# A change to a kernel

A Trainium2 kernel in raw Bass. Each change is traced through the code before it is run; then its result is given, and at the end why.

## The reference

~~~python
import math
import jax, jax.numpy as jnp
from jax import lax
import numpy as np
D_MODEL = 1024
BATCH = 1
SEQ = 1024
DEPTH = 1
N_MEM = 256
HEAD_DIM = 64
N_DIL_HEADS = 8
N_FOX_HEADS = 8
DIL_WIDTH = N_DIL_HEADS * HEAD_DIM
FOX_WIDTH = N_FOX_HEADS * HEAD_DIM
MIX_WIDTH = DIL_WIDTH + FOX_WIDTH
IN_WIDTH = 3 * DIL_WIDTH + 3 * FOX_WIDTH + N_FOX_HEADS
DIL_CONFIGS = ((128, 1), (512, 4), (2048, 16))
BLOCK = 128
N_XATTN_HEADS = 4
XATTN_HEAD_DIM = D_MODEL // N_XATTN_HEADS
D_FF = 4 * D_MODEL
EPS = 1e-6
NEG = -1e30
kernel_name = "hybrid_dilated_fox_block"
def _rmsnorm(x, g):
    x32 = x.astype(jnp.float32)
    y = x32 * lax.rsqrt(jnp.mean(x32 * x32, axis=-1, keepdims=True) + EPS) * g.astype(jnp.float32)
    return y.astype(x.dtype)
def _alibi_slopes(n):
    return 2.0 ** (-(jnp.arange(1, n + 1, dtype=jnp.float32) * (8.0 / n)))
def _dilated_branch(q, k, v, slopes, window, dilation):
    B, S, H, Dh = q.shape
    span = dilation * BLOCK
    s_pad = -(-S // span) * span
    pad = ((0, 0), (0, s_pad - S), (0, 0), (0, 0))
    q, k, v = (jnp.pad(a, pad) for a in (q, k, v))
    L = s_pad // dilation
    nb = L // BLOCK
    def to_res(a):
        return a.reshape(B, L, dilation, H, Dh).transpose(0, 2, 1, 3, 4).reshape(B, dilation, nb, BLOCK, H, Dh)
    def with_prev(a):
        prev = jnp.pad(a, ((0, 0), (0, 0), (1, 0), (0, 0), (0, 0), (0, 0)))[:, :, :-1]
        return jnp.concatenate([prev, a], axis=3)
    qr = to_res(q)
    kb = with_prev(to_res(k))
    vb = with_prev(to_res(v))
    steps = window // dilation
    qi = jnp.arange(BLOCK)[:, None]
    kj = jnp.arange(2 * BLOCK)[None, :]
    delta = qi + BLOCK - kj
    blk = jnp.arange(nb)[:, None, None]
    valid = (delta >= 0) & (delta <= steps) & ((blk > 0) | (kj >= BLOCK))
    dist = (delta * dilation).astype(jnp.float32)
    bias = jnp.where(valid[:, None], -slopes[None, :, None, None] * dist[None, None], NEG)
    scale = 1.0 / math.sqrt(Dh)
    s = jnp.einsum('brnqhd,brnkhd->brnhqk', qr, kb).astype(jnp.float32) * scale + bias[None, None]
    lse = jax.nn.logsumexp(s, axis=-1)
    p = jnp.exp(s - lse[..., None])
    o = jnp.einsum('brnhqk,brnkhd->brnqhd', p, vb.astype(jnp.float32))
    o = o.reshape(B, dilation, L, H, Dh).transpose(0, 2, 1, 3, 4).reshape(B, s_pad, H, Dh)[:, :S]
    lse = lse.transpose(0, 1, 2, 4, 3).reshape(B, dilation, L, H).transpose(0, 2, 1, 3).reshape(B, s_pad, H)[:, :S]
    return o, lse
def _dilated_attention(q, k, v):
    slopes = _alibi_slopes(q.shape[2])
    outs, lses = [], []
    for window, dilation in DIL_CONFIGS:
        o, lse = _dilated_branch(q, k, v, slopes, window, dilation)
        outs.append(o)
        lses.append(lse)
    w = jax.nn.softmax(jnp.stack(lses, axis=0), axis=0)
    o = jnp.sum(w[..., None] * jnp.stack(outs, axis=0), axis=0)
    return o.astype(q.dtype)
def _forgetting_attention(q, k, v, log_f):
    B, S, H, Dh = q.shape
    nb = S // BLOCK
    c = jnp.cumsum(log_f, axis=1).transpose(0, 2, 1)
    qb = q.reshape(B, nb, BLOCK, H, Dh).transpose(1, 0, 2, 3, 4)
    cq = c.reshape(B, H, nb, BLOCK).transpose(2, 0, 1, 3)
    kpos = jnp.arange(S)
    scale = 1.0 / math.sqrt(Dh)
    def one_block(args):
        qblk, cblk, n = args
        s = jnp.einsum('bqhd,bkhd->bhqk', qblk, k).astype(jnp.float32) * scale
        s = s + (cblk[..., :, None] - c[:, :, None, :])
        qpos = n * BLOCK + jnp.arange(BLOCK)
        s = jnp.where((kpos[None, :] <= qpos[:, None])[None, None], s, NEG)
        p = jax.nn.softmax(s, axis=-1)
        return jnp.einsum('bhqk,bkhd->bqhd', p.astype(v.dtype), v)
    o = lax.map(one_block, (qb, cq, jnp.arange(nb)))
    return o.transpose(1, 0, 2, 3, 4).reshape(B, S, H, Dh)
def _hybrid_mixer(h, w_in, b_forget, w_out):
    B, S, _ = h.shape
    z = h @ w_in
    o0 = 3 * DIL_WIDTH
    o1 = o0 + 3 * FOX_WIDTH
    qa, ka, va = jnp.split(z[..., :o0], 3, axis=-1)
    qf, kf, vf = jnp.split(z[..., o0:o1], 3, axis=-1)
    gate = z[..., o1:]
    shp_a = (B, S, N_DIL_HEADS, HEAD_DIM)
    shp_f = (B, S, N_FOX_HEADS, HEAD_DIM)
    ya = _dilated_attention(qa.reshape(shp_a), ka.reshape(shp_a), va.reshape(shp_a))
    log_f = jax.nn.log_sigmoid(gate.astype(jnp.float32) + b_forget.astype(jnp.float32))
    yf = _forgetting_attention(qf.reshape(shp_f), kf.reshape(shp_f), vf.reshape(shp_f), log_f)
    y = jnp.concatenate([ya.reshape(B, S, DIL_WIDTH), yf.reshape(B, S, FOX_WIDTH).astype(ya.dtype)], axis=-1)
    return y @ w_out
def _cross_attention(h, m, w_xq, w_xk, w_xv, w_xo):
    B, S, _ = h.shape
    M = m.shape[1]
    q = (h @ w_xq).reshape(B, S, N_XATTN_HEADS, XATTN_HEAD_DIM)
    k = (m @ w_xk).reshape(B, M, N_XATTN_HEADS, XATTN_HEAD_DIM)
    v = (m @ w_xv).reshape(B, M, N_XATTN_HEADS, XATTN_HEAD_DIM)
    s = jnp.einsum('bqhd,bkhd->bhqk', q, k).astype(jnp.float32) / math.sqrt(XATTN_HEAD_DIM)
    p = jax.nn.softmax(s, axis=-1)
    o = jnp.einsum('bhqk,bkhd->bqhd', p.astype(v.dtype), v).reshape(B, S, N_XATTN_HEADS * XATTN_HEAD_DIM)
    return o @ w_xo
def _sq_relu_mlp(h, w_up, w_down):
    a = jax.nn.relu(h @ w_up)
    return (a * a) @ w_down
def setup_inputs(seed: int = 0) -> dict:
    key = jax.random.key(seed)
    ks = jax.random.split(key, 16)
    f32 = jnp.float32
    def w(k, shape):
        return jax.random.normal(k, shape, f32) * shape[0] ** -0.5
    def gain(k):
        return 1.0 + 0.05 * jax.random.normal(k, (D_MODEL,), f32)
    return {
        "x": jax.random.normal(ks[0], (BATCH, SEQ, D_MODEL), f32),
        "mem": jax.random.normal(ks[1], (BATCH, N_MEM, D_MODEL), f32),
        "g_mix": gain(ks[2]),
        "w_in": w(ks[3], (D_MODEL, IN_WIDTH)),
        "b_forget": 0.1 * jax.random.normal(ks[4], (N_FOX_HEADS,), f32),
        "w_out": w(ks[5], (MIX_WIDTH, D_MODEL)),
        "g_xattn": gain(ks[6]),
        "g_mem": gain(ks[7]),
        "w_xq": w(ks[8], (D_MODEL, N_XATTN_HEADS * XATTN_HEAD_DIM)),
        "w_xk": w(ks[9], (D_MODEL, N_XATTN_HEADS * XATTN_HEAD_DIM)),
        "w_xv": w(ks[10], (D_MODEL, N_XATTN_HEADS * XATTN_HEAD_DIM)),
        "w_xo": w(ks[11], (N_XATTN_HEADS * XATTN_HEAD_DIM, D_MODEL)),
        "g_mlp": gain(ks[12]),
        "w_up": w(ks[13], (D_MODEL, D_FF)),
        "w_down": w(ks[14], (D_FF, D_MODEL)),
        "g_final": gain(ks[15]),
    }
def reference(x, mem, g_mix, w_in, b_forget, w_out, g_xattn, g_mem, w_xq, w_xk, w_xv, w_xo,
              g_mlp, w_up, w_down, g_final):
    m = _rmsnorm(mem, g_mem)
    for _ in range(DEPTH):
        x = x + _hybrid_mixer(_rmsnorm(x, g_mix), w_in, b_forget, w_out)
        x = x + _cross_attention(_rmsnorm(x, g_xattn), m, w_xq, w_xk, w_xv, w_xo)
        x = x + _sq_relu_mlp(_rmsnorm(x, g_mlp), w_up, w_down)
    return _rmsnorm(x, g_final)
_drawn_inputs = setup_inputs
def setup_inputs(seed=0):
    import zlib
    import numpy as np
    out = dict(_drawn_inputs(seed))
    spreads = {}
    factors = {'b_forget': 2.707, 'g_xattn': 8.0, 'g_mem': 7.854, 'g_mlp': 6.335}
    for name, (base, spread) in spreads.items():
        noise = np.random.default_rng([zlib.crc32(name.encode()), seed]).standard_normal(out[name].shape)
        drawn = base * np.exp(spread * noise) if base else spread * noise
        out[name] = __import__('jax').numpy.asarray(drawn.astype(out[name].dtype))
    for name, factor in factors.items():
        out[name] = (out[name] * factor).astype(out[name].dtype)
    return out
~~~

## The kernel

This version passes the check below. Parts that the changes do not touch are left out, as marked.

~~~python
import math
from contextlib import ExitStack
import numpy as np
import concourse.bass as bass
from concourse import mybir
P = 128
T = 1024
D = 1024
KT = D // P
TT = T // P
HALF = 512
N_MEM = 256
MT = N_MEM // P
HEAD = 64
PAIRS = 8
STEPS = 16
# ... lines 17 to 28 left out
PRODUCTS = 3 * KT
# ... lines 30 to 32 left out
def gaps():
    room = []
    for u in range(STEPS):
        n, n1 = KEY_BLOCKS[u], KEY_BLOCKS[(u + 1) % STEPS]
        first = 1.0 + 0.1 * n
        room += [first, max(0.2, 2.5 + 0.25 * n1 - 0.1 * n - first)]
    return room
def pair_steps(has_next):
# ... lines 41 to 47 stand in the diff
        order.append(("T", u))
        if u in VT_STEPS and has_next:
            order.append(("VT", VT_STEPS.index(u)))
        if u == 0:
            order.append(("last", len(PAIR_TILES) - 1))
        for part in range(2):
            upto = round(total * sum(room[:2 * u + part + 1]) / sum(room))
            while done < upto:
                j, r0 = divmod(done, PRODUCTS)
                r1 = min(PRODUCTS, r0 + upto - done)
                order.append(("G", j, r0, r1))
# ... lines 59 to 64 stand in the diff
X_STEPS = [("S", 0), ("S", 1), ("N", 0), ("S", 2), ("N", 1), ("Q",), ("N", 2),
           ("T", 0), ("T", 1), ("S", 3), ("S", 4), ("N", 3),
           ("T", 2), ("O", 0, 0), ("N", 4), ("S", 5),
           ("T", 3), ("O", 0, 1), ("N", 5), ("S", 6),
           ("T", 4), ("O", 1, 0), ("N", 6), ("S", 7),
# ... lines 70 to 75 stand in the diff
    f32, f32r = mybir.dt.float32, mybir.dt.float32r
    ALU, ACT, AX = mybir.AluOpType, mybir.ActivationFunctionType, mybir.AxisListType
    x_t = x[0].rearrange("(t p) d -> t p d", p=P)
    out_t = out[0].rearrange("(t p) d -> t p d", p=P)
    mem_t = mem[0].rearrange("(t p) d -> t p d", p=P)
# ... lines 81 to 84 left out
    bias_rows = nc.dram_tensor("bias_rows", (2 * PAIRS, 8, T), f32).ap()
# ... lines 86 to 88 left out
    act_hi = at("act_hi", [P, KT, T], f32r, 0)
    act_lo = at("act_lo", [P, KT, T], f32r, 32)
    X = at("X", [P, TT, D], f32, 64)
    ident = at("ident", [P, P], f32, 96)
# ... lines 93 to 107 left out
    w_hi = [at(f"w_hi{i}", [P, 1024], f32r, kb) for i, kb in enumerate(slot_kb)]
    w_lo = [at(f"w_lo{i}", [P, 1024], f32r, kb + 4) for i, kb in enumerate(slot_kb)]
# ... lines 110 to 131 left out
    c_hn = [at(f"c_hn{i}", [P, D], f32, 174 + 4 * i) for i in range(2)]
    c_gain = at("c_gain", [P, D], f32, 182)
    x_hn = [at(f"x_hn{i}", [P, D], f32, kb) for i, kb in enumerate((186, 202))]
    x_gain = at("x_gain", [P, D], f32, 198)
    m_gain = at("m_gain", [P, D], f32, 186)
    m_in = at("m_in", [P, D], f32, 130)
# ... lines 138 to 148 left out
    f_hn = [at(f"f_hn{i}", [P, D], f32, 106 + 4 * i) for i in range(2)]
    f_gain = at("f_gain", [P, D], f32, 114)
    with ExitStack() as ctx:
        def sem(name):
            return ctx.enter_context(nc.semaphore(name))
        psS = [ctx.enter_context(nc.psum_tensor(f"psS{i}", [P, 1024], f32)) for i in range(2)]
        psG = [ctx.enter_context(nc.psum_tensor(f"psG{i}", [P, HALF], f32)) for i in range(2)]
        psO = ctx.enter_context(nc.psum_tensor("psO", [P, 2, HALF], f32))
        psX = [psS[0][:], psS[1][:], psO[:].rearrange("p a n -> p (a n)")]
        consts_loaded = sem("consts_loaded")
        b_loaded = sem("b_loaded")
# ... lines 160 to 165 stand in the diff
        gate_zeroed = sem("gate_zeroed")
        gate_loaded = sem("gate_loaded")
        gate_hi_done = sem("gate_hi_done")
        gate_lo_done = sem("gate_lo_done")
# ... lines 170 to 175 left out
        lo_done = sem("lo_done")
        tile_done = sem("tile_done")
        tile_out = sem("tile_out")
# ... lines 179 to 188 left out
        pT_done = sem("pT_done")
        pv_done = sem("pv_done")
        o_out = sem("o_out")
        yt_done = sem("yt_done")
        y_hi = sem("y_hi")
        y_lo = sem("y_lo")
# ... lines 195 to 215 left out
        B_TILES = PRO_TILES + 7 * len(PAIR_TILES)
# ... lines 217 to 223 left out
        B_BLOCKS = 3 * PAIRS
        def body_tile(p, j):
            return p * len(PAIR_TILES) + (PRO_TILES + j + 1)
        def pair_slot(par, chunk):
            return (3 * (1 - par) + chunk) % 2
        OUT_SLOTS = (3, 4, 5, 6, 0, 1, 2, 7)
# ... lines 230 to 236 stand in the diff
                return i, (1, 2, 3, 4, 1, 5, 2, 6)[m]
            return m % 2, m // 2 + (3 if m % 2 == 0 else -1)
        N_M, N_C, N_X, N_F = TT, TT + MT, 2 * TT + MT, 3 * TT + MT
        C_OUT, C_XK, C_XV, C_XQ, C_XO, C_MLP = 0, 8, 16, 24, 32, 40
        G_OUT = B_TILES
        G_XK = G_OUT + 2 * TT
        G_XV = G_XK + KT
        G_XQ = G_XV + 2 * KT
        G_PV = G_XQ + 2 * KT
# ... lines 246 to 251 stand in the diff
            return w[:, :, c:c + P]
        @block.sync
        def _(sp):
            def gain(i, dst, g):
                sp.dma_start(dst[:], g.rearrange("(a d) -> a d", a=1).to_broadcast([P, D])).then_inc(gain_loaded[i], 16)
            def raw_pair(p, j, col=None):
                src = w_in_k[:, :, bass.ds(col, P)] if col is not None else pair_cols(w_in_k, p, j)
                if not isinstance(p, int) or 3 * p + j:
                    sp.wait_ge(lo_done, p * 3 + j)
                    sp.sem_inc(raw_gate, 1)
                sp.dma_start(raw[0][:].rearrange("p (k n) -> p k n", n=P), src).then_inc(rawB, 16)
# ... lines 263 to 267 left out
            def raw_block(m, i, src, shape):
                sp.wait_ge(lo_done, m + (B_BLOCKS - 1))
                sp.dma_start(shape(raw[i]), src).then_inc(rawC[i], 16)
            for t in range(TT):
                if t == 1:
                    gain(0, a_gain, g_mix)
                    sp.dma_start(ident[:], ident_c).then_inc(consts_loaded, 16)
                sp.dma_start(X[:, t, :], x_t[t]).then_inc(x_loaded[t], 16)
# ... lines 276 to 313 left out
            def two_rows(w, half, i):
                return w[:, 2 * i:2 * i + 2, half * HALF:(half + 1) * HALF]
            def rows(r):
                return r[:].rearrange("p (k n) -> p k n", n=HALF)
            def cols(r):
                return r[:].rearrange("p (k n) -> p k n", n=P)
            def out_block(m):
                if m == 4:
                    sp.wait_ge(pv_done, PAIRS * STEPS)
                else:
# ... lines 324 to 339 stand in the diff
            for first, w in ((C_XK, w_xk_k), (C_XV, w_xv_k), (C_XQ, w_xq_k)):
                with sp.Fori(0, 4) as c:
                    for i in range(2):
                        raw_block(c * 2 + (first + i), i, w[:, :, bass.ds(c * 256 + i * P, P)], cols)
            for m in range(8):
                raw_block(C_XO + m, m % 2, two_rows(w_xo_k, m // 4, m % 4), rows)
                if m == 5:
                    sp.wait_ge(tile_done, G_XO)
                    gain(3, x_gain, g_mlp)
# ... lines 349 to 354 left out
            sp.wait_ge(tile_done, G_MLP + (GROUPS - 1) * MLP_TILES + 8)
# ... lines 356 to 362 left out
        def _(pe):
            def split_products(dst, parts, last_inc=None):
                n = len(parts)
                for k, (sh, sl, mh, ml) in enumerate(parts):
                    nc.tensor.matmul(dst, sh, mh, start=(k == 0), stop=False)
                    nc.tensor.matmul(dst, sh, ml, start=False, stop=False)
                    mm = nc.tensor.matmul(dst, sl, mh, start=False, stop=(k == n - 1))
# ... lines 370 to 372 left out
            def proj(j, chunk, half, r0, r1, slots):
                for r in range(r0, r1):
                    k, part = divmod(r, 3)
                    hi, lo = col_block(*slots[chunk], k)
# ... lines 377 to 379 left out
                    mm = nc.tensor.matmul(psG[j % 2][:], a, b, start=(r == 0), stop=(r == 23))
                    if r == 23:
                        mm.then_inc(tile_done, 1)
            def scores(par, h, qb, u):
                n = (qb + 1) * P
                rows_q = slice(qb * P, (qb + 1) * P)
                for c in range(0, n, HALF):
# ... lines 387 to 389 left out
                    mm = nc.tensor.matmul(dst, qb_[par][h][:, rows_q], klb[par][h][:, keys], start=False, stop=True)
                mm.then_inc(qk_done, 1)
            def v_transposes(i, region):
                for b in range(4):
                    c = (4 * i + b) * P
                    mm = nc.tensor.transpose(psS[region][:, HALF + b * P:HALF + (b + 1) * P], vT[:, c:c + P], ident[:])
                mm.then_inc(vt_done, 1)
            def norm_tr(n, src):
# ... lines 398 to 400 left out
                for k in range(KT):
                    mm = nc.tensor.transpose(psS[n % 2][:, k * P:(k + 1) * P], src[:, k * P:(k + 1) * P], ident[:])
                mm.then_inc(n_tr, 1)
# ... lines 404 to 407 left out
            for j, (chunk, half) in enumerate(FIRST_TILES):
# ... lines 409 to 412 left out
                if j < 3:
                    pe.wait_ge(lo_done, j + 1)
                if j == 3:
                    pe.wait_ge(gate_lo_done, 1)
                if j >= 2:
                    pe.wait_ge(tile_out, j - 1)
                proj(j, chunk, half, 0, PRODUCTS, slots)
                if j < 2:
                    norm_tr(TT // 2 + 2 * j, a_hn[0])
                    norm_tr(TT // 2 + 2 * j + 1, a_hn[1])
            for i in range(2):
                v_transposes(i, i)
# ... lines 425 to 430 stand in the diff
                    h, qb = STEP[u % STEPS]
                    if kind == "T":
                        pe.wait_ge(exp_done, p * 16 + (u + 1))
                        for b in range(qb + 1):
                            mm = nc.tensor.transpose(psS[u % 2][:, b * P:(b + 1) * P], S_of(u)[:, b * P:(b + 1) * P], ident[:])
                        mm.then_inc(tr_done, 1)
                    elif kind == "QK":
                        if u >= 2:
                            pe.wait_ge(pT_done, p * 16 + (u - 1))
                        if u == STEPS:
                            pe.wait_ge(tile_out, body_tile(p, 3))
                            pe.wait_ge(bias_loaded[1 - par], bias_count(p, par))
                            scores(1 - par, 0, 0, u)
                        else:
                            if u == 3:
                                pe.wait_ge(tile_out, body_tile(p, -1))
                                pe.wait_ge(vt_out, p * 2 + 2)
# ... lines 448 to 453 stand in the diff
                        else:
                            pe.wait_ge(vt_out, p * 2 + 3)
                        v_transposes(u, 0)
                    elif kind == "G":
                        j, r0, r1 = ev[1:]
                        chunk, half = PAIR_TILES[j]
                        if r0 == 0:
                            pe.wait_ge(tile_out, body_tile(p, j - 2))
                            if half == 0:
                                pe.wait_ge(lo_done, p * 3 + (3 + chunk + 1))
                        slot = pair_slot(par, chunk)
                        proj(j, 0, half, r0, r1, [(w_hi[slot], w_lo[slot])])
                    elif kind == "PV":
                        if u == 0:
                            pe.wait_ge(vt_out, p * 2 + 2)
                        pe.wait_ge(pT_done, p * 16 + (u + 1))
                        if u >= 2:
                            pe.wait_ge(o_out, p * 16 + (u - 1))
                        for b in range(qb + 1):
                            mm = nc.tensor.matmul(psO[:, u % 2, 0:HEAD], pT[:, b * P:(b + 1) * P],
                                                  V[par][:, b, h * HEAD:(h + 1) * HEAD], start=(b == 0), stop=(b == qb))
                        mm.then_inc(pv_done, 1)
# ... lines 476 to 484 left out
            def token_tile(psum, t, slots4):
                parts = []
                for k in range(KT):
                    i = slots4[k // 2]
                    cs = slice((k % 2) * HALF, (k % 2 + 1) * HALF)
# ... lines 490 to 497 stand in the diff
                        if t == 0:
                            pe.wait_ge(lo_done, B_BLOCKS + block0 + 4 * half + 4)
                        pe.wait_ge(tile_out, g - 1)
# ... lines 501 to 529 stand in the diff
            pe.wait_ge(n_lo, N_M + MT)
            with pe.Fori(0, 4) as c:
                for i in range(2):
                    pe.wait_ge(lo_done, c * 2 + (B_BLOCKS + C_XK + i + 1))
                    pe.wait_ge(tile_out, c * 2 + (G_XK + i - 1))
                    mem_chunk(G_XK + i, X_SLOTS[i]).then_inc(tile_done, 1)
            last_norm_trs(N_C, c_hn)
            def xv_step(c, i, last):
                if not last:
                    pe.wait_ge(lo_done, c * 2 + (B_BLOCKS + C_XV + i + 2))
                    if not (isinstance(c, int) and c == 0 and i == 0):
                        pe.wait_ge(tile_out, c * 4 + (G_XV + 2 * i - 1))
                    mem_chunk(1 - i, X_SLOTS[1 - i]).then_inc(tile_done, 1)
                pe.wait_ge(tile_out, c * 4 + (G_XV + 2 * i + 1))
                for b in range(MT):
                    mm = nc.tensor.transpose(psO[:, i, b * P:(b + 1) * P], vxT[:, i, b * P:(b + 1) * P], ident[:])
                mm.then_inc(tile_done, 1)
            pe.wait_ge(lo_done, B_BLOCKS + C_XV + 1)
            pe.wait_ge(tile_out, G_XV)
            mem_chunk(0, X_SLOTS[0]).then_inc(tile_done, 1)
# ... lines 550 to 554 left out
            pe.wait_ge(n_lo, N_C + TT)
            def q_tile(i, half, bank):
                tok = slice(half * HALF, (half + 1) * HALF)
                split_products(psG[bank][:], [(*col_block(w_hi[X_SLOTS[i]], w_lo[X_SLOTS[i]], k), act_hi[:, k, tok], act_lo[:, k, tok])
                                              for k in range(KT)]).then_inc(tile_done, 1)
# ... lines 560 to 569 left out
            def x_scores(t):
# ... lines 571 to 576 left out
                for h in range(X_HEADS):
                    for c in range(2):
                        mm = nc.tensor.matmul(psX[t % 3][:, h * N_MEM:(h + 1) * N_MEM], qx[:, 2 * h + c, t * P:(t + 1) * P],
                                              kx[:, 2 * h + c, :], start=(c == 0), stop=(c == 1))
                mm.then_inc(sx_done, 1)
            def x_transposes(t):
                pe.wait_ge(sx_norm, t + 1)
                for b in range(2 * X_HEADS):
                    h, c = divmod(b, 2)
                    mm = nc.tensor.transpose(psX[t % 3][:, b * P:(b + 1) * P], Sx[t % 3][:, h, c * P:(c + 1) * P], ident[:])
                mm.then_inc(sx_tr, 1)
            def x_outputs(q, part):
                pe.wait_ge(sx_pT, 2 * q + 2)
                for h in (2 * part, 2 * part + 1):
                    g = G_PV + X_HEADS * q + h
                    pe.wait_ge(tile_out, g - 1)
                    for jj in range(2):
                        j = 2 * h + jj
                        for c in range(MT):
                            mm = nc.tensor.matmul(psG[g % 2][:, jj * 256:(jj + 1) * 256], vx[:, c, j * P:(j + 1) * P],
                                                  pTx[q % 2][:, 2 * h + c, :], start=(c == 0), stop=(c == MT - 1))
                    mm.then_inc(tile_done, 1)
            for ev in X_STEPS:
                if ev[0] == "S":
                    x_scores(ev[1])
                elif ev[0] == "T":
                    x_transposes(ev[1])
                elif ev[0] == "O":
                    x_outputs(*ev[1:])
# ... lines 606 to 612 stand in the diff
                    first = isinstance(g, int)
                    if half == 0:
                        pe.wait_ge(lo_done, g * 8 + (B_BLOCKS + C_MLP + c + 1))
                    if first and c == 0:
                        pe.wait_ge(n_lo, N_X + (half + 1) * TT // 2)
                    pe.wait_ge(tile_out, g * MLP_TILES + (G_MLP + j - 1))
                    tok = slice(half * HALF, (half + 1) * HALF)
                    split_products(psG[j % 2][:], [(*col_block(w_hi[MLP_SLOTS[c]], w_lo[MLP_SLOTS[c]], k), act_hi[:, k, tok], act_lo[:, k, tok])
                                                   for k in range(KT)]).then_inc(tile_done, 1)
                    if first and j == 1:
                        last_norm_trs(N_X, x_hn)
                for t in range(TT):
                    for half in range(2):
                        j = 8 + 2 * t + half
                        cs = slice(half * HALF, (half + 1) * HALF)
                        if t == 0 and half == 0:
                            pe.wait_ge(lo_done, g * 8 + (B_BLOCKS + C_MLP + 8))
                        pe.wait_ge(tile_out, g * MLP_TILES + (G_MLP + j - 1))
                        tok = slice(t * P, (t + 1) * P)
                        split_products(psG[half][:], [(a_hi[:, c, tok], a_lo[:, c, tok], w_hi[MLP_SLOTS[4 + c]][:, cs], w_lo[MLP_SLOTS[4 + c]][:, cs])
                                                      for c in range(4)]).then_inc(tile_done, 1)
# ... lines 634 to 637 left out
        def _(act):
            def split_hi(dst, src, sem_, *waits):
# ... lines 640 to 642 left out
            def sq(n, src, *waits):
                for s_, v in waits:
                    act.wait_ge(s_, v)
                if n:
                    act.wait_ge(n_sq, n)
                nc.scalar.activation(psO[:].rearrange("p a n -> p (a n)"), src, ACT.Square, accum_out=sum_sq[:, n % 2:n % 2 + 1]).then_inc(n_sq, 1)
            def root(n):
                i = slice(n % 2, n % 2 + 1)
                act.wait_ge(n_var, n + 1)
                nc.scalar.activation(std[:, i], var[:, i], ACT.Sqrt).then_inc(n_std, 1)
# ... lines 653 to 655 left out
            def act_tile(t):
                return act_hi[:, :, t * P:(t + 1) * P]
# ... lines 658 to 667 left out
            def qk_hi_out(j, chunk, half, a):
                tok = slice(half * HALF, (half + 1) * HALF)
                for h in range(2):
                    src = psG[j % 2][h * HEAD:(h + 1) * HEAD, :]
# ... lines 672 to 676 left out
            for j, (chunk, half) in enumerate(FIRST_TILES):
                if chunk in (Q_, K_) and j < PRO_TILES - 1:
                    act.wait_ge(tile_done, j + 1)
                    qk_hi_out(j, chunk, half, 0)
                if chunk == V_ and half == 1:
                    act.wait_ge(tile_out, 5)
# ... lines 683 to 687 left out
                if chunk == Q_ and half == 1:
                    split_hi(w_hi[1][:], raw[0][:], hi_done, (rawB, 64))
# ... lines 690 to 694 left out
            act.wait_ge(cum_stored, 64)
            def block_hi(m, slot, value=None, i=None):
                if m is not None:
                    i, n = raw_of(m)
# ... lines 699 to 704 stand in the diff
                    if kind == "T":
                        n = KEY_BLOCKS[u] * P
                        act.wait_ge(tr_done, p * 16 + (u + 1))
                        nc.scalar.activation(pT[:, 0:n], psS[u % 2][:, 0:n], ACT.Copy).then_inc(pT_done, 1)
                        if u + 1 < STEPS or has_next:
                            exp_step(u + 1, p * 16 + (u + 2))
# ... lines 711 to 716 stand in the diff
                    elif kind == "tile" and PAIR_TILES[u][0] != V_ and u != LAST:
                        act.wait_ge(tile_done, body_tile(p, u))
                        qk_hi_out(u, *PAIR_TILES[u], 1 - par)
                    ahead = SPLIT_AT.get((kind, u))
                    if ahead and has_next and (splits or ahead < 3):
                        act.wait_ge(tile_done, body_tile(p, {1: -1, 2: 1, 3: 4}[ahead]))
                        split_hi(w_hi[pair_slot(par, ahead)][:], raw[0][:], hi_done, (rawB, p * 48 + 16 * (3 + ahead + 1)))
            with act.Fori(0, 3) as it:
                for par in range(2):
# ... lines 726 to 739 stand in the diff
                norm_hi(N_M + t, mT_hi[:, :, t * P:(t + 1) * P])
            def residual_norm_act(g0, n0, extra):
                for t in range(TT):
                    n = n0 + t
                    sq(n, X[:, t, :], (tile_out, g0 + TT + t + 1))
                    root(n)
                    if t >= 2:
                        norm_hi(n - 2, act_tile(t - 2))
                    extra(t)
            def last_norm_his(n0):
# ... lines 750 to 755 left out
            with act.Fori(0, 4) as c:
                for i in range(2):
                    act.wait_ge(tile_done, c * 2 + (G_XK + i + 1))
                    block_hi(None, X_SLOTS[i], c * 16 + 16 * raw_of(C_XK + 2 + i)[1], i)
            last_norm_his(N_C)
            with act.Fori(0, 4) as c:
                for i in range(2):
                    act.wait_ge(tile_done, c * 4 + (G_XV + 2 * i + 1))
                    block_hi(None, X_SLOTS[i], c * 16 + 16 * raw_of(C_XV + 2 + i)[1], i)
            with act.Fori(0, 3) as c:
                for i in range(2):
                    act.wait_ge(tile_done, c * 4 + (G_XQ + 2 * i + 2))
# ... lines 768 to 838 left out
        def _(dve):
            def lo_part(dst, src, hi, sem_):
                nc.vector.tensor_tensor(dst, src, hi.bitcast(f32), ALU.subtract).then_inc(sem_, 1)
# ... lines 842 to 862 left out
            def act_tile(a, t):
                return a[:, :, t * P:(t + 1) * P]
            def block_lo(n, slot, raw_slot, places=None):
                dve.wait_ge(hi_done, n + 1)
                hi, lo = places or (w_hi[slot], w_lo[slot])
                lo_part(lo[:], raw[raw_slot][:], hi[:], lo_done)
            def later_lo(m, slot):
                block_lo(B_BLOCKS + m, slot, raw_of(m)[0])
# ... lines 871 to 884 left out
            def tile_rest(j, chunk, half, a, hi_count):
                tok = slice(half * HALF, (half + 1) * HALF)
                if chunk == V_:
                    nc.vector.tensor_copy(vT[:, tok], psG[j % 2][:]).then_inc(tile_out, 1)
                else:
                    dve.wait_ge(qk_hi, hi_count)
                    for h in range(2):
                        src = psG[j % 2][h * HEAD:(h + 1) * HEAD, :]
# ... lines 893 to 929 left out
            def max_step(u, value):
                n = KEY_BLOCKS[u % STEPS] * P
                dve.wait_ge(qk_done, value)
                dve.sem_inc(max_gate, 1)
                nc.vector.tensor_tensor_reduce(out=S_of(u), in0=psS[u % 2][:, 0:n], in1=mask[:, T - n:T], scale=-1.0,
                                               scalar=3.0e38, op0=ALU.add, op1=ALU.min,
                                               accum_out=row_max[:, u % 2:u % 2 + 1]).then_inc(max_done, 1)
            for i in range(2):
                dve.wait_ge(vt_done, i + 1)
                v_out(i, 0, i)
# ... lines 940 to 945 stand in the diff
                    h, qb = STEP[u % STEPS]
                    if kind == "QK":
                        if u == STEPS and splits and par == 1:
                            dve.wait_ge(mask_loaded, it * 16 + 32)
                        max_step(u, p * 16 + (u + 1))
                    elif kind == "PV":
                        i = slice(u % 2, u % 2 + 1)
# ... lines 953 to 956 left out
                        dst = X[:, qb, bass.ds(p * P + h * HEAD, HEAD)]
                        nc.vector.tensor_scalar(dst, psO[:, u % 2, 0:HEAD], row_inv[:, i], None,
                                                ALU.mult).then_inc(o_out, 1)
                    elif kind == "tile":
                        chunk, half = PAIR_TILES[u]
# ... lines 962 to 967 stand in the diff
                    elif kind == "VT":
                        dve.wait_ge(vt_done, p * 2 + (u + 3))
                        v_out(u, 1 - par, 0)
                    elif kind == "T" and not has_next and u in OUT_STEPS:
                        m = OUT_STEPS.index(u)
                        later_lo(C_OUT + m, OUT_SLOTS[m])
                    ahead = SPLIT_AT.get((kind, u))
                    if ahead and has_next and (splits or ahead < 3):
                        block_lo(p * 3 + (3 + ahead), pair_slot(par, ahead), 0)
            with dve.Fori(0, 3) as it:
                for par in range(2):
# ... lines 979 to 998 stand in the diff
            dve.wait_ge(x_loaded[TT - 1], 32)
            add_residual(G_OUT + TT - 1, TT - 1, 0)
            norm_var(N_M + 1)
            norm_scale(N_M + 1, m_in[:], c_hn[1], m_gain, (gain_loaded[2], 16))
            for t in range(MT):
                norm_lo(N_M + t, mT_lo[:, :, t * P:(t + 1) * P], mT_hi[:, :, t * P:(t + 1) * P])
# ... lines 1005 to 1010 stand in the diff
                        norm_lo(n - 2, act_tile(act_lo, t - 2), act_tile(act_hi, t - 2))
                    norm_scale(n, X[:, t, :], hn[n % 2], gain_t, (gain_sem, 16), (n_tr, n - 1))
                    extra(t)
            def last_norm_los(n0):
                for t in (TT - 2, TT - 1):
                    norm_lo(n0 + t, act_tile(act_lo, t), act_tile(act_hi, t))
            def extra_c(t):
                if t in (2, 3):
                    later_lo(C_XK + t - 2, X_SLOTS[t - 2])
            residual_norm_dve(G_OUT, N_C, c_hn, c_gain, gain_loaded[1], extra_c)
            with dve.Fori(0, 4) as c:
                for i in range(2):
                    dve.wait_ge(tile_done, c * 2 + (G_XK + i + 1))
                    nc.vector.tensor_copy(kx[:, bass.ds(c * 2 + i, 1), :].rearrange("p o n -> p (o n)"),
                                          psG[(G_XK + i) % 2][:, 0:N_MEM]).then_inc(tile_out, 1)
                    block_lo(c * 2 + (B_BLOCKS + C_XK + 2 + i), X_SLOTS[i], i)
            last_norm_los(N_C)
            def xv_out(c, i, last):
                block_lo(c * 2 + (B_BLOCKS + C_XV + 2 + i), X_SLOTS[i], i)
                if not last:
                    dve.wait_ge(tile_done, c * 4 + (G_XV + 2 * i + 2))
                    nc.vector.tensor_copy(vxT[:, 1 - i, :], psG[1 - i][:, 0:N_MEM]).then_inc(tile_out, 1)
                dve.wait_ge(tile_done, c * 4 + (G_XV + 2 * i + (2 if last else 3)))
                nc.vector.tensor_copy(vx[:, :, bass.ds(c * 256 + i * P, P)],
                                      psO[:, i, 0:N_MEM].rearrange("p (b d) -> p b d", d=P)).then_inc(tile_out, 1)
            dve.wait_ge(tile_done, G_XV + 1)
            nc.vector.tensor_copy(vxT[:, 0, :], psG[0][:, 0:N_MEM]).then_inc(tile_out, 1)
# ... lines 1038 to 1067 left out
            def x_out_lo(q, part):
                for h in (2 * part, 2 * part + 1):
                    g = G_PV + X_HEADS * q + h
                    dve.wait_ge(hi_out, X_HEADS * q + h + 1)
                    tok = slice(q * 256, (q + 1) * 256)
# ... lines 1073 to 1095 left out
            def mlp_group(g, first, last):
                for j in range(8):
                    half, c = divmod(j, 4)
                    cs = slice(half * HALF, (half + 1) * HALF)
# ... lines 1100 to 1111 left out
                for t in range(TT):
                    for half in range(2):
                        dve.wait_ge(tile_done, g * MLP_TILES + (G_MLP + 8 + 2 * t + half + 1))
                        cs = slice(half * HALF, (half + 1) * HALF)
# ... lines 1116 to 1136 left out
def _shape_constants():
    ident = np.eye(P, dtype=np.float32)
# ... lines 1139 to 1148 left out
def kernel(**inputs):
# ... lines 1150 to 1153 left out
    for name in _INS:
        a = np.ascontiguousarray(inputs[name])
        arrays[f"in_{name}_dram"] = a
        args.append(nc.dram_tensor(f"in_{name}_dram", a.shape, mybir.dt.from_np(a.dtype), kind="ExternalInput").ap())
    for name, a in _shape_constants().items():
        arrays[f"const_{name}_dram"] = a
        args.append(nc.dram_tensor(f"const_{name}_dram", a.shape, mybir.dt.from_np(a.dtype), kind="ExternalInput").ap())
    args.append(nc.dram_tensor("out_0_dram", (1, T, D), mybir.dt.float32, kind="ExternalOutput").ap())
# ... lines 1162 to 1164 left out
~~~

## The check

Each version is built for the chip and then run in the instruction-level simulator with its race detector on. The run must end, and the outputs must be finite and agree with the reference within bounds. A version can fail by a data race, a semaphore race, a deadlock, NaN or inf, wrong values, a read of memory that it has not written, or a refusal by the build. The simulator fills memory that was never written with NaN and refuses most reads of bytes that still belong to an earlier tile.

## Change 1, to the kernel above

~~~diff
--- before.py
+++ after.py
@@ -41,7 +41,7 @@
     room = gaps()
     total = PRODUCTS * len(PAIR_TILES) if has_next else 0
     order = []
-    done = 0
+    done = early = 0
     for u in range(STEPS):
         if u + 1 < STEPS or has_next:
             order.append(("QK", u + 1))
@@ -59,6 +59,17 @@
                 if r1 == PRODUCTS:
                     order.append(("tile", j))
                 done += r1 - r0
+            if not has_next:
+                if u in Y_STEPS:
+                    e = 4 * Y_STEPS.index(u) + 2 * part
+                    order += [("Y", e), ("Y", e + 1)]
+                elif u > Y_STEPS[-1]:
+                    upto = round(EARLY_PRODUCTS * (2 * (u - Y_STEPS[-1]) + part - 1) / (2 * (STEPS - 1 - Y_STEPS[-1]) - 1))
+                    while early < upto:
+                        t, r0 = divmod(early, Y_PRODUCTS)
+                        r1 = min(Y_PRODUCTS, r0 + upto - early)
+                        order.append(("P", t, r0, r1))
+                        early += r1 - r0
             if part == 0:
                 order.append(("PV", u))
     return order
@@ -70,6 +81,9 @@
            ("T", 5), ("O", 1, 1), ("N", 7),
            ("T", 6), ("O", 2, 0), ("T", 7), ("O", 2, 1), ("O", 3, 0), ("O", 3, 1)]
 Q_LAST = ((0, 0), (1, 0), (0, 1), (1, 1))
+Y_STEPS = (1, 2, 3, 4)
+Y_PRODUCTS = 3 * (PAIRS - 1)
+EARLY_PRODUCTS = 2 * Y_PRODUCTS - 12
 VT_STEPS = (8, 10)
 def hybrid_layer(nc, x, mem, g_mix, w_in, b_forget, w_out, g_xattn, g_mem, w_xq, w_xk, w_xv, w_xo,
                  g_mlp, w_up, w_down, g_final, ident_c, masks_c, bias_c, out):
@@ -160,6 +174,7 @@
         bias_stored = sem("bias_stored")
         gain_loaded = [sem(f"gain_loaded{i}") for i in range(5)]
         x_loaded = [sem(f"x_loaded{i}") for i in range(TT)]
+        x_rest = [sem(f"x_rest{i}") for i in range(2)]
         m_loaded = [sem(f"m_loaded{i}") for i in range(MT)]
         rawB = sem("rawB_loaded")
         rawC = [sem(f"rawC_loaded{i}") for i in range(2)]
@@ -230,7 +245,9 @@
         XO_SLOTS = (3, 4, 2, 1, 0, 5, 6, 7)
         X_SLOTS = (3, 4)
         MLP_SLOTS = XO_SLOTS
-        OUT_STEPS = (1, 4, 7, 11)
+        LAST_COL = (PAIRS - 1) * P
+        Y_PARTS = 2 * TT + 2
+        OUT_STEPS = (1, 3, 5, 7)
         def raw_of(m):
             if m < 8:
                 i = (0, 0, 0, 0, 1, 0, 1, 0)[m]
@@ -246,6 +263,13 @@
         G_XO = G_PV + 2 * KT
         G_MLP = G_XO + 2 * TT
         MLP_TILES = 8 + 2 * TT
+        def y_part(e):
+            if e < 2 * TT:
+                t, part = divmod(e, 2)
+                n = 4 - part
+                return psG[part][:, 0:n * P].rearrange("p (k t) -> p k t", t=P), slice(4 * part, 4 * part + n), slice(t * P, (t + 1) * P)
+            i = e - 2 * TT
+            return psS[i][:, 0:HALF], PAIRS - 1, slice(i * HALF, (i + 1) * HALF)
         block = ctx.enter_context(nc.Block())
         def pair_cols(w, p, j):
             c = (p // 4) * 3 * HALF + {V_: 2, Q_: 0, K_: 1}[j] * HALF + (p % 4) * P
@@ -324,16 +348,22 @@
                     before = max([n for n in range(m) if raw_of(n)[0] == raw_of(m)[0]], default=-1)
                     sp.wait_ge(lo_done, B_BLOCKS + before + 1)
                 sp.dma_start(rows(raw[raw_of(m)[0]]), two_rows(w_out_k, m // 4, m % 4)).then_inc(rawC[raw_of(m)[0]], 16)
-            for m in range(6):
-                out_block(m)
+            out_block(0)
             for t in range(TT):
-                sp.wait_ge(yt_done, t + 1)
-                sp.dma_start(X[:, t, :], x_t[t]).then_inc(x_loaded[t], 16)
-                if t in (1, 2):
-                    out_block(5 + t)
-                if t == 3:
-                    gain(2, m_gain, g_mem)
-                    sp.dma_start(m_in[:], mem_t[0]).then_inc(m_loaded[0], 16)
+                sp.wait_ge(yt_done, 2 * t + 2)
+                sp.dma_start(X[:, t, 0:LAST_COL], x_t[t][:, 0:LAST_COL]).then_inc(x_loaded[t], 16)
+                if t in (1, 4, 7):
+                    out_block(1 + t // 3)
+            out_block(5)
+            out_block(4)
+            for i in range(2):
+                sp.wait_ge(yt_done, 2 * TT + i + 1)
+                for t in range(4 * i, 4 * i + 4):
+                    sp.dma_start(X[:, t, LAST_COL:D], x_t[t][:, LAST_COL:D]).then_inc(x_rest[i], 16)
+            gain(2, m_gain, g_mem)
+            sp.dma_start(m_in[:], mem_t[0]).then_inc(m_loaded[0], 16)
+            out_block(6)
+            out_block(7)
             gain(1, c_gain, g_xattn)
             sp.wait_ge(n_hn, N_M + 1)
             sp.dma_start(m_in[:], mem_t[1]).then_inc(m_loaded[1], 16)
@@ -425,6 +455,19 @@
             pe.wait_ge(bias_loaded[0], 64)
             pe.wait_ge(tile_out, PRO_TILES - 1)
             scores(0, 0, 0, 0)
+            def out_product(t, r):
+                k, part = divmod(r, 3)
+                tok, cs = slice(t * P, (t + 1) * P), slice((k % 2) * HALF, (k % 2 + 1) * HALF)
+                hi, lo = w_hi[OUT_SLOTS[k // 2]][:, cs], w_lo[OUT_SLOTS[k // 2]][:, cs]
+                a, b = ((act_hi, hi), (act_hi, lo), (act_lo, hi))[part]
+                return nc.tensor.matmul(psG[t % 2][:], a[:, k, tok], b, start=(r == 0), stop=(r == PRODUCTS - 1))
+            def early_products(t, r0, r1):
+                for r in range(r0, r1):
+                    if r == 0:
+                        pe.wait_ge(y_lo, 2 * TT - 1 + t)
+                    if t == 0 and r % 6 == 0:
+                        pe.wait_ge(lo_done, B_BLOCKS + C_OUT + r // 6 + 1)
+                    out_product(t, r)
             def pair_pe(p, par, has_next):
                 for ev in pair_steps(has_next):
                     kind, u = ev[0], ev[1]
@@ -448,6 +491,19 @@
                             elif u == 14 and has_next:
                                 pe.wait_ge(vt_out, p * 2 + 4)
                             scores(par, h, qb, u)
+                    elif kind == "Y":
+                        t, part = divmod(u, 2)
+                        if u == 0:
+                            pe.wait_ge(o_out, p * 16)
+                            pe.wait_ge(tile_out, body_tile(p, -1))
+                        if u >= 2:
+                            pe.wait_ge(y_lo, u - 1)
+                        for b in range(4 - part):
+                            k = 4 * part + b
+                            mm = nc.tensor.transpose(psG[part][:, b * P:(b + 1) * P], X[:, t, k * P:(k + 1) * P], ident[:])
+                        mm.then_inc(yt_done, 1)
+                    elif kind == "P":
+                        early_products(*ev[1:])
                     elif kind == "VT":
                         if u == 0:
                             pe.wait_ge(tile_out, body_tile(p, 1))
@@ -490,8 +546,8 @@
                     tok = slice(t * P, (t + 1) * P)
                     parts.append((act_hi[:, k, tok], act_lo[:, k, tok], w_hi[i][:, cs], w_lo[i][:, cs]))
                 return split_products(psum[:], parts)
-            def residual_product(g0, block0, w_slots, n0, hn, before):
-                for half in range(2):
+            def residual_product(g0, block0, w_slots, n0, hn, halves, before):
+                for half in halves:
                     for t in range(TT):
                         g = g0 + half * TT + t
                         before(half, t)
@@ -501,29 +557,33 @@
                         token_tile(psG[g % 2], t, w_slots[4 * half:4 * half + 4]).then_inc(tile_done, 1)
                         if half and t >= 2:
                             norm_tr(n0 + t - 2, hn[(n0 + t) % 2])
-            def y_transposes(t):
-                pe.wait_ge(o_out, PAIRS * STEPS)
-                pe.wait_ge(pT_done, PAIRS * STEPS)
+            def last_y_transposes(i):
+                pe.wait_ge(o_out, PAIRS * STEPS - (3, 0)[i])
+                pe.wait_ge(pT_done, PAIRS * STEPS - 1 + i)
+                for b in range(4):
+                    mm = nc.tensor.transpose(psS[i][:, b * P:(b + 1) * P], X[:, 4 * i + b, LAST_COL:D], ident[:])
+                mm.then_inc(yt_done, 1)
+            last_y_transposes(0)
+            early_products(1, EARLY_PRODUCTS - Y_PRODUCTS, Y_PRODUCTS)
+            last_y_transposes(1)
+            for t in range(TT):
+                if t == 0:
+                    pe.wait_ge(y_lo, 2 * TT + 1)
+                if t == TT // 2:
+                    pe.wait_ge(y_lo, Y_PARTS)
                 if t >= 2:
-                    pe.wait_ge(y_lo, t - 1)
-                for k in range(KT):
-                    mm = nc.tensor.transpose(psS[t % 2][:, k * P:(k + 1) * P], X[:, t, k * P:(k + 1) * P], ident[:])
-                mm.then_inc(yt_done, 1)
+                    pe.wait_ge(tile_out, G_OUT + t - 1)
+                for r in range(Y_PRODUCTS if t < 2 else 0, PRODUCTS):
+                    mm = out_product(t, r)
+                mm.then_inc(tile_done, 1)
             def before_out(half, t):
-                if half == 0:
-                    if t == 0:
-                        y_transposes(0)
-                    if t + 1 < TT:
-                        y_transposes(t + 1)
-                    pe.wait_ge(y_lo, t + 1)
-                elif t == 1:
-                    pe.wait_ge(y_lo, TT)
+                if t == 1:
                     for i in range(MT):
                         norm_tr(N_M + i, c_hn[i])
             def last_norm_trs(n0, hn):
                 for t in (TT - 2, TT - 1):
                     norm_tr(n0 + t, hn[(n0 + t) % 2])
-            residual_product(G_OUT, C_OUT, OUT_SLOTS, N_C, c_hn, before_out)
+            residual_product(G_OUT, C_OUT, OUT_SLOTS, N_C, c_hn, (1,), before_out)
             def mem_chunk(g, slot):
                 return split_products(psG[g % 2][:, 0:N_MEM],
                                       [(*col_block(w_hi[slot], w_lo[slot], k), mT_hi[:, k, :], mT_lo[:, k, :]) for k in range(KT)])
@@ -606,7 +666,7 @@
                 elif ev[0] == "Q":
                     pe.wait_ge(tile_out, G_XQ + 14)
                     q_tile(1, 1, 1)
-            residual_product(G_XO, C_XO, XO_SLOTS, N_X, x_hn, lambda half, t: None)
+            residual_product(G_XO, C_XO, XO_SLOTS, N_X, x_hn, (0, 1), lambda half, t: None)
             def mlp_group(g):
                 for j in range(8):
                     half, c = divmod(j, 4)
@@ -699,6 +759,10 @@
                     value = 16 * n
                 act.wait_ge(rawC[i], value)
                 nc.scalar.activation(w_hi[slot][:], raw[i][:], ACT.Copy).then_inc(hi_done, 1)
+            def y_hi_out(e):
+                act.wait_ge(yt_done, e + 1)
+                src, k, tok = y_part(e)
+                nc.scalar.activation(act_hi[:, k, tok], src, ACT.Copy).then_inc(y_hi, 1)
             def pair_act(p, par, has_next, splits):
                 for ev in pair_steps(has_next):
                     kind, u = ev[0], ev[1]
@@ -711,6 +775,8 @@
                         if not has_next and u in OUT_STEPS:
                             m = OUT_STEPS.index(u)
                             block_hi(C_OUT + m, OUT_SLOTS[m])
+                    elif kind == "Y":
+                        y_hi_out(u)
                     elif kind == "last":
                         act.wait_ge(tile_done, body_tile(p, -1))
                         qk_hi_out(LAST, *PAIR_TILES[LAST], par)
@@ -726,14 +792,12 @@
                     pair_act(it * 2 + par, par, True, True)
             pair_act(6, 0, True, False)
             pair_act(7, 1, False, False)
-            for t in range(TT):
-                act.wait_ge(yt_done, t + 1)
-                nc.scalar.activation(act_tile(t), psS[t % 2][:].rearrange("p (k t) -> p k t", t=P), ACT.Copy).then_inc(y_hi, 1)
-                if t in (1, 2, 3, 4):
-                    block_hi(C_OUT + 3 + t, OUT_SLOTS[3 + t])
-                if t == 6:
-                    sq(N_M, m_in[:], (m_loaded[0], 16))
-                    root(N_M)
+            for e in (2 * TT, 2 * TT + 1):
+                y_hi_out(e)
+            for m in range(4, 8):
+                block_hi(C_OUT + m, OUT_SLOTS[m])
+            sq(N_M, m_in[:], (m_loaded[0], 16))
+            root(N_M)
             sq(N_M + 1, m_in[:], (m_loaded[1], 16))
             root(N_M + 1)
             for t in range(MT):
@@ -940,6 +1004,10 @@
             dve.wait_ge(mask_loaded, 16)
             max_step(0, 1)
             dve.wait_ge(cum_stored, 64)
+            def y_split(e):
+                dve.wait_ge(y_hi, e + 1)
+                src, k, tok = y_part(e)
+                lo_part(act_lo[:, k, tok], src, act_hi[:, k, tok], y_lo)
             def pair_dve(it, p, par, has_next, splits):
                 for ev in pair_steps(has_next):
                     kind, u = ev[0], ev[1]
@@ -962,6 +1030,8 @@
                         dve.wait_ge(tile_done, body_tile(p, u))
                         if u != LAST:
                             tile_rest(u, chunk, half, 1 - par, p * 4 + (4 + QK_COUNT.get(u, 0)))
+                    elif kind == "Y":
+                        y_split(u)
                     elif kind == "last":
                         dve.wait_ge(tile_done, body_tile(p, -1))
                         tile_rest(LAST, *PAIR_TILES[LAST], par, p * 4 + 4)
@@ -979,20 +1049,17 @@
                     pair_dve(it, it * 2 + par, par, True, True)
             pair_dve(3, 6, 0, True, False)
             pair_dve(3, 7, 1, False, False)
-            def y_split(t):
-                dve.wait_ge(y_hi, t + 1)
-                lo_part(act_tile(act_lo, t), psS[t % 2][:].rearrange("p (k t) -> p k t", t=P), act_tile(act_hi, t), y_lo)
             def add_residual(g, t, half):
                 dve.wait_ge(tile_done, g + 1)
                 cs = slice(half * HALF, (half + 1) * HALF)
                 nc.vector.tensor_tensor(X[:, t, cs], X[:, t, cs], psG[g % 2][:], ALU.add).then_inc(tile_out, 1)
-            for t in range(TT):
-                y_split(t)
-                if t in (1, 2, 3, 4):
-                    later_lo(C_OUT + 3 + t, OUT_SLOTS[3 + t])
-                if t >= 1:
-                    dve.wait_ge(x_loaded[t - 1], 32)
-                    add_residual(G_OUT + t - 1, t - 1, 0)
+            for e in (2 * TT, 2 * TT + 1):
+                y_split(e)
+            for t in range(1, TT):
+                dve.wait_ge(x_loaded[t - 1], 32)
+                add_residual(G_OUT + t - 1, t - 1, 0)
+                if t in (2, 3, 4, 5):
+                    later_lo(C_OUT + 2 + t, OUT_SLOTS[2 + t])
                 if t == 6:
                     norm_var(N_M)
                     norm_scale(N_M, m_in[:], c_hn[0], m_gain, (gain_loaded[2], 16))
@@ -1005,6 +1072,8 @@
             def residual_norm_dve(g0, n0, hn, gain_t, gain_sem, extra):
                 for t in range(TT):
                     n = n0 + t
+                    if g0 == G_OUT and t % 4 == 0:
+                        dve.wait_ge(x_rest[t // 4], 64)
                     add_residual(g0 + TT + t, t, 1)
                     norm_var(n)
                     if t >= 2:
~~~

### Trace

1. The hunks, in order.
 - `pair_steps`: adds counter `early` and, for `not has_next` (pair 7 only), events `("Y", e)` and `("P", t, r0, r1)`.
 - Constants: `Y_STEPS` 1..4, `Y_PRODUCTS` = 3*7 = 21, `EARLY_PRODUCTS` = 42 - 12 = 30.
 - Semaphores: `x_rest[0..1]`.
 - `LAST_COL` = 896, `Y_PARTS` = 18, `OUT_STEPS` becomes (1, 3, 5, 7).
 - `y_part(e)`: source psG[0]/psG[1] for e < 16, psS[0]/psS[1] for e = 16, 17.
 - SP: X reloaded in two column parts; out blocks issued 0, 1, 2, 3, 5, 4, 6, 7.
 - PE: `out_product`, `early_products`, Y and P branches, `last_y_transposes`, first-half products moved out of `residual_product`, which now takes `halves`.
 - ACT: `y_hi_out`, tail reordered.
 - DVE: `y_split(e)`, tail reordered, `x_rest` wait in `residual_norm_dve`.

2. Y events. Step 1 gives e = 0, 1 | 2, 3; step 4 gives 12, 13 | 14, 15. Does X hold finished data? Y 0 waits `o_out, p * 16` = 112, which is every output of pairs 0..6, columns 0..895. Part 0 transposes k = 0..3 and part 1 k = 4..6, so column 896 onward, still being written by pair 7, is not read. Psum banks: Y 0 also waits `tile_out, body_tile(7, -1)` = `B_TILES`, so all projections are out of psG and their reads of act_hi/act_lo are over. Overwriting act_hi is therefore ordered.

3. Bank reuse by Y: e >= 2 waits `y_lo, u - 1`. For e = 2 that is 1, the split of e = 0 from the same bank; for e = 15 it is 14, the split of e = 13. The DVE split waits `y_hi`, so ACT has also read by then. Could this wait make a cycle? PE order in step 1 is QK 2, T 1, Y 0, Y 1, PV 1, Y 2, Y 3; ACT and DVE follow the same list. ACT's T 1 needs `max_done` from DVE's earlier QK 2 and `rawC[0]` 16 from block 0, which is issued before any `yt_done` wait. No cycle there.

4. Out blocks under the new steps. Block 1 is issued after `yt_done` 4 (e = 3, step 1) and `lo_done` B_BLOCKS+1; ACT needs it at T 3. Block 2 follows `yt_done` 10 (e = 9, step 3), needed at T 5. Block 3 follows `yt_done` 16 (step 4), needed at T 7. Each is ahead of its consumer in every engine's order. Block 5 waits B_BLOCKS+4 and goes to raw[0] with count 80; block 4 waits `pv_done` 128 and goes to raw[1] with count 16. ACT takes 4 before 5, and these are separate semaphores, so the swapped issue is harmless. Blocks 6 and 7 wait B_BLOCKS+5 and +6, which DVE reaches at t = 2 and 3 of its tail. The bytes of slots 5 and 6 (`slot_kb`) stand in omitted lines; whether their earlier write at T 5 and T 7 meets a live buffer cannot be read here.

5. Early products, starts. t = 0 waits `y_lo` 15, meaning e = 14, the last part in psG[0]; t = 1 waits 16, meaning e = 15 in psG[1]. Weight waits fall at r = 0, 6, 12, 18 with B_BLOCKS+1..+4, one block per two k. The groups stay open in two different banks. The Trainium skill's PSUM page says `first_mm` clears written bits only in the bank it targets, so starting psG[1] leaves psG[0] accumulating. PV and scores use other banks. Accumulation is sound as long as each r is issued exactly once.

6. Is each r issued exactly once? The count is `upto = round(30 * (2 * (u - 4) + part - 1) / 21)`, since 2 * (15 - 4) - 1 = 21.
 - u = 5: part 0 gives 30*1/21 = 1.43, so 1; part 1 gives 2.86, so 3.
 - u = 6: 4.29 and 5.71, so 4 and 6.
 - u = 11 part 1: 30*14/21 = 20.
 - u = 12: 30*15/21 = 21.43, so 21; then 22.86, so 23, which starts t = 1.
 - u = 15 part 0: numerator 2*11 + 0 - 1 = 21, giving 30.
 - u = 15 part 1: numerator 2*11 + 1 - 1 = 22, giving 31.43, so 31.

7. Does part 1 of u = 15 really run? The loop is `for part in range(2)`, and the new block stands inside it under `elif u > Y_STEPS[-1]`, with no guard on part. With `early` = 30, `divmod(30, 21)` = (1, 9) and r1 = min(21, 9 + 31 - 30) = 10. The event `("P", 1, 9, 10)` is appended. PE's branch runs `early_products(1, 9, 10)`, so r = 9 is issued.

8. What follows on PE? After the pair: `early_products(1, EARLY_PRODUCTS - Y_PRODUCTS, Y_PRODUCTS)`, that is r = 9..20. r = 9 is issued a second time. `start=(r == 0)` is false, so the matmul adds. r = 9 is k = 3, part 0, the hi·hi product: `act_hi[:, 3, 128:256]` with w_hi of slot 4, upper half. Nothing between clears psG[1]; the final loop for t = 1 issues only r = 21, 22, 23. The output projection of tokens 128..255, columns 0..511, thus counts attention columns 384..511 twice. That is the main term of one of eight k blocks, far above rounding.

9. Can it be masked? `add_residual` adds psG[1] into X unchanged, and later norms, cross attention and MLP read that X. The values stay finite. Tile t = 0 has its 21 products once, then 21..23.

10. Tail on psS. `last_y_transposes(0)` waits `pT_done` 127, ACT's copy of step 14 out of psS[0]; (1) waits 128, step 15. It also waits `o_out` 125, which by itself is enough only if steps 13..15 of `STEP` have qb >= 4. `STEP` is omitted, so this stays open. Call (1) waits 128, so its own reads are covered.

11. X reload. Columns 0..895 follow `yt_done` 2t+2. The rest follows 17 or 18, four DMAs per semaphore; DVE waits the full 64 at t = 0 and 4. Half 0 waits `x_loaded[t]` 32. Are the later products ordered? t >= 2 waits `tile_out, G_OUT + t - 1`, the residual of t - 2; t = 0 waits `y_lo` 17 and t = 4 waits 18, covering k = 7 for each half of the tokens. Norm transposes into psS come after `y_lo` 18.

12. ACT's tail: `sq` writes psO after `yt_done` 18, hence after `o_out` 128. SP's m_in and m_gain loads follow the same count. Half-1 products wait `lo_done` B_BLOCKS+8, and nothing before DVE's `later_lo(7)` at t = 5 needs it. Operands: `y_split` has one PSUM input and one SBUF input of matching shape, legal on the Vector engine.

13. Weighing. The duplicated product is certain on every schedule and gives finite, wrong numbers. Possible earlier faults (the `o_out` 125 wait against the unseen `STEP`, the earlier slot fills) rest on unseen lines and show no defect. The forecast is a completed run with wrong values, starting from token tile 1.

Verdict before the run: it gives wrong values (chance of passing: 5 in 100).

### Result

The version gave wrong values.

~~~text
output 0 (1, 1024, 1024): relative error 8.609e-02 (under 2e-2 is asked for); farthest at (0, 181, 120): 2.76103138923645 for -1.3519046306610107
~~~

## Trying a fix

Steps 6 to 8 found this fault. The message's farthest element (0, 181, 120) is token 181 of tile t = 1, in output columns 0..511, the product that receives r = 9 twice. The repair must stop `upto` at `EARLY_PRODUCTS`, where the call after the pair resumes.

~~~diff
--- before.py
+++ after.py
@@ -65,5 +65,5 @@
                     order += [("Y", e), ("Y", e + 1)]
                 elif u > Y_STEPS[-1]:
-                    upto = round(EARLY_PRODUCTS * (2 * (u - Y_STEPS[-1]) + part - 1) / (2 * (STEPS - 1 - Y_STEPS[-1]) - 1))
+                    upto = min(EARLY_PRODUCTS, round(EARLY_PRODUCTS * (2 * (u - Y_STEPS[-1]) + part - 1) / (2 * (STEPS - 1 - Y_STEPS[-1]) - 1)))
                     while early < upto:
                         t, r0 = divmod(early, Y_PRODUCTS)
~~~

The cap changes only part 1 of u = 15: `upto` falls from 31 to 30, its loop appends nothing, and r = 9..20 of t = 1 are issued once by the call after the pair. No semaphore count moves, since these products increment none. The failed run ended with a value comparison and no race report, so the open points of `STEP` and the slot fills weigh little. A second value error hidden by the first remains the small risk. Chance of passing: 95 in 100.

The patched version passed the check.

The patched version passed, which bears out that the repeated product was the whole value error; it was not run on a chip. The patch cures the fault: each r is issued once, no wait is added, and every part of the change stays. It gives up nothing. Another place to mend is the divisor: one that counts the last half-step too would end at `EARLY_PRODUCTS` without the cap, but that was not run.

## Why change 1 failed

The deciding rule is the code's own arithmetic: the quota's last trip has to equal the count of products at which the fixed remainder starts (30, that is r = 9 of t = 1). The Trainium skill's PSUM page adds that a matmul without `first_mm` accumulates where the bit is set, so a chip would also produce the wrong sum (not run). Before the change, one `split_products` call per token tile issued all its products, with no second issuer.

The trace in hindsight. The forecast of wrong values was right, by the real cause. Steps 6 and 7 decided it, with the quotas 30 and 31 at u = 15, and step 8 found the repeat of r = 9; all three hold. Steps 4 and 10 left doubts on omitted lines: the earlier fill of slots 5 and 6, and the `o_out` 125 wait against `STEP`. The patched version keeps both the fills at T 5 and T 7 and the wait `PAIRS * STEPS - (3, 0)[i]`, and it passes, which settles both for the simulator only.

To carry over. When accumulating products are split between a rounded quota schedule and a fixed remainder, evaluate the quota at its last trip, every sub-part included, and check that it equals the remainder's start so that each product is issued once.
